# A change to a kernel

A Trainium2 kernel in raw Bass. Each change is traced through the code before it is run; then its result is given, and at the end why.

## The inputs

From the reference program:

~~~python
D_MODEL = 1024
BATCH = 1
SEQ = 256
DEPTH = 2
CHUNK = 64
N_MIXERS = 2
N_HEADS = 16
HEAD_DIM = D_MODEL // N_HEADS
IDX_HEADS = 8
IDX_DIM = 64
TOPK_MAX = 256
Q_BLOCK = 128
ATTN_SPLITS = (D_MODEL, 2 * D_MODEL, 3 * D_MODEL,
               3 * D_MODEL + IDX_HEADS * IDX_DIM,
               3 * D_MODEL + IDX_HEADS * IDX_DIM + IDX_DIM)
ATTN_PROJ = 3 * D_MODEL + IDX_HEADS * IDX_DIM + IDX_DIM + IDX_HEADS
SSM_WIDTH = D_MODEL
SSM_GROUP = 16
SSM_GROUPS = SSM_WIDTH // SSM_GROUP
SSM_STATE = 64
SSM_GROUP_BLOCK = 16
D_FF = 2816
CONV_WIDTH = 3
EPS = 1e-6
kernel_name = 'hybrid_dsa_s5_convffn_adaln'
_drawn_inputs = setup_inputs
def setup_inputs(seed: int = 0) -> dict:
    key = jax.random.key(seed)
    ks = jax.random.split(key, 24)
    f32 = jnp.float32
    n_attn = (DEPTH + 1) // 2
    n_ssm = DEPTH // 2
    G, P, GS = SSM_GROUPS, SSM_STATE, SSM_GROUP
    def nrm(k, shape, std):
        return std * jax.random.normal(k, shape, f32)
    lam_im_base = math.pi * jnp.arange(P, dtype=f32)
    return {
        'x': nrm(ks[0], (BATCH, SEQ, D_MODEL), 1.0),
        'c': nrm(ks[1], (BATCH, D_MODEL), 1.0),
        'mod_w': nrm(ks[2], (DEPTH, D_MODEL, 6 * D_MODEL), 0.5 * D_MODEL ** -0.5),
        'mod_b': nrm(ks[3], (DEPTH, 6 * D_MODEL), 0.02),
        'norm_mix_g': 1.0 + nrm(ks[4], (DEPTH, D_MODEL), 0.02),
        'norm_ffn_g': 1.0 + nrm(ks[5], (DEPTH, D_MODEL), 0.02),
        'attn_w_in': nrm(ks[6], (n_attn, D_MODEL, ATTN_PROJ), D_MODEL ** -0.5),
        'attn_w_out': nrm(ks[7], (n_attn, D_MODEL, D_MODEL), D_MODEL ** -0.5),
        'ssm_w_in': nrm(ks[8], (n_ssm, D_MODEL, SSM_WIDTH), D_MODEL ** -0.5),
        'ssm_lam_re': -0.5 + nrm(ks[9], (n_ssm, G, P), 0.01),
        'ssm_lam_im': lam_im_base + nrm(ks[10], (n_ssm, G, P), 0.01),
        'ssm_log_dt': jax.random.uniform(ks[11], (n_ssm, G), f32,
                                         minval=math.log(1e-3), maxval=math.log(1e-1)),
        'ssm_b_re': nrm(ks[12], (n_ssm, G, P, GS), (2.0 * GS) ** -0.5),
        'ssm_b_im': nrm(ks[13], (n_ssm, G, P, GS), (2.0 * GS) ** -0.5),
        'ssm_c_re': nrm(ks[14], (n_ssm, G, GS, P), 0.5),
        'ssm_c_im': nrm(ks[15], (n_ssm, G, GS, P), 0.5),
        'ssm_d': nrm(ks[16], (n_ssm, G, GS), 1.0),
        'ssm_w_glu': nrm(ks[17], (n_ssm, SSM_WIDTH, 2 * D_MODEL), SSM_WIDTH ** -0.5),
        'ffn_w_up': nrm(ks[18], (DEPTH, D_MODEL, 2 * D_FF), D_MODEL ** -0.5),
        'ffn_conv_w': nrm(ks[19], (DEPTH, CONV_WIDTH, 2 * D_FF), CONV_WIDTH ** -0.5),
        'ffn_conv_b': nrm(ks[20], (DEPTH, 2 * D_FF), 0.02),
        'ffn_w_down': nrm(ks[21], (DEPTH, D_FF, D_MODEL), D_FF ** -0.5),
        'final_g': 1.0 + nrm(ks[22], (D_MODEL,), 0.02),
    }
def setup_inputs(seed=0):
    import zlib
    import numpy as np
    out = dict(_drawn_inputs(seed))
    spreads = {}
    factors = {'norm_mix_g': 2.717,
     'norm_ffn_g': 6.643,
     'ssm_lam_re': 200.0,
     'ffn_conv_b': 7.192,
     'final_g': 24.568,
     'ssm_lam_im': 64.0,
     'ssm_log_dt': 64.0,
     'ssm_b_re': 64.0,
     'ssm_b_im': 64.0,
     'ssm_c_re': 64.0,
     'ssm_c_im': 64.0}
    for name, (base, spread) in spreads.items():
        noise = np.random.default_rng([zlib.crc32(name.encode()), seed]).standard_normal(out[name].shape)
        drawn = base * np.exp(spread * noise) if base else spread * noise
        out[name] = __import__('jax').numpy.asarray(drawn.astype(out[name].dtype))
    for name, factor in factors.items():
        out[name] = (out[name] * factor).astype(out[name].dtype)
    return out
~~~

## The kernel

This version passes the check below. Parts that the changes do not touch are left out, as marked.

~~~python
from contextlib import ExitStack
import numpy as np
import concourse.bass as bass
from concourse import mybir
from concourse.bass import ds
F32 = mybir.dt.float32
F32R = mybir.dt.float32r
ALU = mybir.AluOpType
ACT = mybir.ActivationFunctionType
AX = mybir.AxisListType
P = 128
D = 1024
KT = D // P
T = 256
HEADS, HD = 16, 64
PAIRS = HEADS // 2
IH = 8
KEEP = T // 4
FF = 2816
FT = FF // P
EPS = 1e-6
RAW, SPL = 6, 3
N_IN = 30
N_OUT = KT
N_FFN = 3 * FT
N_SIN = KT
N_GLU = 2 * KT
W_IN = 0
W_OUT = W_IN + N_IN
W_FFN0 = W_OUT + N_OUT
W_SIN = W_FFN0 + N_FFN
W_GLU = W_SIN + N_SIN
W_FFN1 = W_GLU + N_GLU
N_SLOTS = W_FFN1 + N_FFN
S_KI, S_WI, S_QI, S_Q, S_K, S_V = 0, 1, 2, 6, 14, 22
CH = 6 * D // 512
MS = 4
LCH = 4
NJ = T // LCH
PR = 32
TWO_PI = 6.283185307179586
ROUND = 12582912.0
C1, C2 = 6.28125, 0.0019350051879882812
C3 = TWO_PI - C1 - C2
NEG = -3.0e38
TAKEN = -3.3e38
MASKED = -1.0e30
PRM = ["lr", "li", "ldt", "dt", "th", "mag", "sin", "cos", "are", "aim", "cre", "cim", "rho", "frac",
       "t0", "t1", "t2", "t3"]
PRM_IN = 3
def build(nc, t):
    with ExitStack() as ctx:
        def sb(name, shape, dt=F32):
            return ctx.enter_context(nc.sbuf_tensor(name, shape, dt))
        def sem(name):
            return ctx.enter_context(nc.semaphore(name))
# ... lines 57 to 69 left out
        ident = sb("ident", [P, P])
        ones = sb("ones", [P, P])
        craw = sb("craw", [P, KT])
        cond = sb("cond", [P, KT])
        prm = sb("prm", [P, len(PRM), PR])
        conv = sb("conv", [P, 2, 4, 2 * FT])
        modc = sb("modc", [P, 2 * 48])
        modb = sb("modb", [P, 2 * 48])
        gains = sb("gains", [P, 5, KT])
# ... lines 79 to 82 left out
        jrow = sb("jrow", [P, NJ])
        slope = sb("slope", [P, HEADS])
        epsc = sb("epsc", [P, 1])
        zrow = sb("zrow", [1, 512], mybir.dt.bfloat16)
        tmp = tmp8[:].rearrange("p (k t) -> p k t", k=KT)
        def carve(cursor, n):
            a = arena[:, cursor[0]:cursor[0] + n]
            cursor[0] += n
            return a
# ... lines 92 to 107 left out
        ATT_END = cur[0]
# ... lines 109 to 137 left out
        def pr(name):
            return prm[:, PRM.index(name), :]
        acc = ctx.enter_context(nc.psum_tensor("acc", [P, 4, 512], F32))
        up = ctx.enter_context(nc.psum_tensor("up", [P, 2, 512], F32))
        gv = ctx.enter_context(nc.psum_tensor("gv", [P, 512], F32))
        misc = ctx.enter_context(nc.psum_tensor("misc", [P, 512], F32))
# ... lines 144 to 146 left out
        prm_in = sem("prm_in")
        early_in = sem("early_in")
# ... lines 149 to 151 left out
        x_in = sem("x_in")
# ... lines 153 to 157 left out
        cols_done = sem("cols_done")
        mod_col = sem("mod_col")
# ... lines 160 to 190 left out
        N_PRM, N_EARLY, N_SMALL = 2, 5, 4
        N_SSM = 4
        block = ctx.enter_context(nc.Block())
        @block.sync
        def _(sp_):
            def load_w(n, i=0, free=True):
                if free:
                    sp_.wait_ge(lo_ready, n + RAW * i - RAW + 1)
                sp_.dma_start(raw[:, n % RAW, :], t["w"][n + RAW * i, :, :]).then_inc(w_loaded[n % RAW], 16)
            def load_m(c, i=0):
                for s in range(MS):
                    if not (isinstance(c, int) and isinstance(i, int) and c + i == 0):
                        sp_.wait_ge(mod_used, (c + i - 1) * MS + s + 1)
                    sp_.dma_start(mraw[:, s, :], t["mw"][(c + i) * MS + s, :, :]).then_inc(m_loaded[s], 16)
            sp_.dma_start(craw[:], t["cond"]).then_inc(cond_in, 16)
            load_m(0)
            for s in range(3 * MS):
                sp_.dma_start(early[:, s, :], t["mw"][MS + s, :, :]).then_inc(m_early[s], 16)
            for n in range(RAW):
                load_w(n, free=False)
            for dst, name in ((conv[:], "conv"), (dcol[:], "dcol"), (slope[:], "slope"), (ndist, "ndist")):
                sp_.dma_start(dst, t[name]).then_inc(small_in, 16)
            load_m(4)
            with sp_.Fori(0, 4) as i:
                for n in range(RAW, 2 * RAW):
                    load_w(n, i)
            for n in range(W_OUT, W_OUT + RAW):
                load_w(n)
            with sp_.Fori(0, 7) as i:
                load_m(5, i)
            load_w(W_OUT + 6)
            load_w(W_OUT + 7)
            for n in range(W_FFN0, W_FFN0 + RAW):
                load_w(n)
            load_m(CH)
            with sp_.Fori(0, 9) as i:
                for n in range(W_FFN0 + RAW, W_FFN0 + 2 * RAW):
                    load_w(n, i)
                load_m(CH + 1, i)
            for n in range(W_FFN0 + 10 * RAW, W_FFN0 + 11 * RAW):
                load_w(n)
            load_m(2 * CH - 2)
            for n in range(W_SIN, W_SIN + 3):
                load_w(n)
            load_m(2 * CH - 1)
            first = W_SIN + 3
            loops = (N_SLOTS - first) // RAW
            with sp_.Fori(0, loops) as i:
                for n in range(first, first + RAW):
                    load_w(n, i)
            for n in range(first + RAW * loops, N_SLOTS):
                load_w(n)
            for m in range(KT):
                sp_.wait_ge(fin_ready, m + 1)
                sp_.dma_start(t["out"][:, m, :], tmp[:, m, :]).then_inc(out_done, 16)
            sp_.wait_ge(out_done, 16 * KT)
        @block.tensor
        def _(pe):
            def three(out, n, cols, xh, xl, first, last, skip=False):
                w_h, w_l = whi[:, n % SPL, cols:cols + P], wlo[:, n % SPL, cols:cols + P]
                pe.matmul(out, w_h, xh, start=first, stop=False, skip_group_check=skip)
                pe.matmul(out, w_h, xl, start=False, stop=False, skip_group_check=skip)
                return pe.matmul(out, w_l, xh, start=False, stop=last, skip_group_check=skip)
            def project(out, n, i=0, phase=None):
                pe.wait_ge(lo_ready, n + RAW * i + 1)
                for k in range(KT):
                    if phase is not None:
                        pe.wait_ge(act_lo, KT * phase + k + 1)
                    mm = three(out, n, k * P, hh[:, k, :], hl[:, k, :], k == 0, k == KT - 1)
                mm.then_inc(slot_used, 1)
            def gemv(c, i=0):
                if not (isinstance(i, int) and c + i == 0):
                    pe.wait_ge(gm_ready, c + i)
                for s in range(MS):
                    src = mraw[:, s, :]
                    if c == 0:
                        pe.wait_ge(m_loaded[s], 16)
                    elif c < 4:
                        src = early[:, (c - 1) * MS + s, :]
                        pe.wait_ge(m_early[(c - 1) * MS + s], 16)
                    else:
                        pe.wait_ge(m_loaded[s], 16 * (c + i - 2))
                    for kk in range(2):
                        k = 2 * s + kk
                        j = k % 4
                        mm = pe.matmul(gv[32 * j:32 * j + 1, :], cond[:, k:k + 1], src[:, kk * 512:kk * 512 + 512],
                                       start=(k < 4), stop=(k >= 4))
                    mm.then_inc(mod_used, 1)
            def columns(c, i=0):
                pe.wait_ge(gm_ready, c + i + 1)
                if not (isinstance(i, int) and c + i == 0):
                    pe.wait_ge(mod_col, c + i)
                for q in range(4):
                    mm = pe.matmul(misc[:, q:q + 1], gm[:, q * P:(q + 1) * P], ones[:, 0:1], start=True, stop=True)
                mm.then_inc(cols_done, 1)
            def open_bank(bank):
                pe.matmul(bank, zrow[:, 0:P], zrow[:], start=True, stop=True, skip_group_check=True)
            def project_two(outs, n, phase, opened=False):
                pe.wait_ge(lo_ready, n + 2)
                for k in range(KT):
                    pe.wait_ge(act_lo, KT * phase + k + 1)
                    for j in range(2):
                        mm = three(outs[j], n + j, k * P, hh[:, k, :], hl[:, k, :], k == 0 and not opened,
                                   k == KT - 1, skip=True)
                        if k == KT - 1:
                            mm.then_inc(slot_used, 1)
            def norm(n, chunks, spread):
                pe.wait_ge(gm_ready, chunks)
                for k in range(KT):
                    pe.wait_ge(sq_ready, KT * n + k + 1)
                    mm = pe.matmul(gv[32 * (k % 4):32 * (k % 4) + 1, 0:T], ones[:, 0:1], tmp[:, k, :],
                                   start=(k < 4), stop=(k >= 4))
                mm.then_inc(ssum, 1)
                pe.wait_ge(sum_row, n + 1)
                pe.wait_ge(mod_col, chunks)
                for h in range(2):
                    mm = pe.matmul(misc[:, 4 + h:5 + h], gm[:, h * P:(h + 1) * P], ones[:, 0:1], start=True, stop=True)
                mm.then_inc(csum, 1)
                for h in range(2):
                    pe.wait_ge(diag_ready, 2 * n + h + 1)
                    mm = pe.matmul(spread[:, h * P:(h + 1) * P], ones[:], diag[:, h, :], start=True, stop=True)
                mm.then_inc(rstd_ready, 1)
            pe.wait_ge(set_up, 2)
            pe.wait_ge(cond_ready, 1)
            gemv(0)
            gemv(1)
            pe.wait_ge(early_in, 16 * N_EARLY)
            columns(0)
            columns(1)
            norm(0, 2, up[:, 0, 0:T])
            gemv(2)
            gemv(3)
            columns(2)
            columns(3)
            for n in range(RAW):
                if n >= 2:
                    pe.wait_ge(qkv_ready, n - 1)
                if n == 0:
                    project_two((up[:, 0, 0:T], up[:, 1, 0:T]), 0, 0)
                elif n > 1:
                    project(up[:, n % 2, 0:T], n)
            pe.wait_ge(qkv_ready, RAW)
            for qt in range(2):
                mm = pe.transpose(misc[:, qt * P:(qt + 1) * P], qkv[:, S_WI, qt * P:(qt + 1) * P], ident[:])
            mm.then_inc(idx_done, 1)
            for step, (qt, keys) in enumerate(((1, T), (0, P))):
                if step:
                    pe.wait_ge(idx_relu, 1)
# ... lines 339 to 351 left out
            with pe.Fori(0, PAIRS // 2) as i:
                def scores(a):
                    pe.wait_ge(stage_ready, 3 * (2 * i + a + 1))
                    pe.wait_ge(act_lo, KT + 2 * i + a - 1)
                    for e in range(2):
                        r = HD * e
                        pe.matmul(acc[:, 2 * a + e, 0:T], stage[r:r + HD, a, 0, P:T], stage[r:r + HD, a, 1, :],
                                  start=True, stop=True)
                        pe.matmul(acc[:, 2 * a + e, T:T + P], stage[r:r + HD, a, 0, 0:P], stage[r:r + HD, a, 1, 0:P],
                                  start=True, stop=True)
                    for kt in range(2):
                        mm = pe.transpose(acc[:, 2 * a + kt, 384:512], stage[:, a, 2, kt * P:(kt + 1) * P], ident[:])
                    mm.then_inc(s_done, 1)
                def turn(a):
                    pe.wait_ge(p_ready, 4 * (2 * i + a + 1))
                    if a:
                        pe.wait_ge(tr_out, 2 * i + 1)
                    for e in range(2):
                        for b, src in ((0, T), (1, 0), (2, P)):
                            mm = pe.transpose(up[:, e, b * P:(b + 1) * P], sp[:, a, e, src:src + P], ident[:])
                    mm.then_inc(tr_done, 1)
                def values(a):
                    pe.wait_ge(tr_out, 2 * i + a + 1)
                    for e in range(2):
                        o = acc[HD * e:HD * e + HD, 2 * a, :]
                        pe.matmul(o[:, 0:T], vsb[:, a, 0, HD * e:HD * e + HD], pt[:, a, e, 0:T], start=True, stop=False)
                        mm = pe.matmul(o[:, P:T], vsb[:, a, 1, HD * e:HD * e + HD], pt[:, a, e, T:T + P],
                                       start=False, stop=True)
                    mm.then_inc(pv_done, 1)
                scores(0)
                scores(1)
                gemv(4, 2 * i)
                turn(0)
                columns(4, 2 * i)
                gemv(5, 2 * i)
                turn(1)
                values(0)
                columns(5, 2 * i)
                values(1)
            for m in range(KT):
                if m >= 4:
                    pe.wait_ge(x_upd, m - 3)
                project(acc[:, (m + 1) % 4, 0:T], W_OUT + m, phase=1 if m == 0 else None)
            norm(1, CH, misc[:, T:2 * T])
            def ffn_phase(layer, base, phase):
                def up_step(par, n_v, i=0):
                    project(up[:, par, 0:T], n_v, i)
                    project(up[:, par, T:2 * T], n_v + 1, i)
                def down_step(par, n, i, s, last=False):
                    pe.wait_ge(lo_ready, n + RAW * i + 1)
                    pe.wait_ge(a_lo, FT * layer + s + 1)
                    for m in range(KT):
                        mm = three(acc[:, m // 2, (m % 2) * T:(m % 2 + 1) * T], n, m * P, ah[:, par, :], al[:, par, :],
                                   False, last, skip=True)
                        if last and m % 2 and m < KT - 1:
                            mm.then_inc(fold_done, 1)
                    mm.then_inc(slot_used, 1)
                open_bank(up[:, 0, :])
                project_two((up[:, 0, 0:T], up[:, 0, T:2 * T]), base, phase, opened=True)
                up_step(1, base + 2)
                for b in range(4):
                    open_bank(acc[:, b, :])
                with pe.Fori(0, 10) as i:
                    if layer == 0:
                        gemv(CH, i)
                    for h in range(2):
                        n = base + 4 + 3 * h
                        down_step(h, n, i, 2 * i + h)
                        pe.wait_ge(conv_s, 4 * (FT * layer + 2 * i + h + 1))
                        up_step(h, n + 1, i)
                        if layer == 0 and h == 0:
                            columns(CH, i)
                if layer == 0:
                    gemv(2 * CH - 2)
                down_step(0, base + 64, 0, 20)
                if layer == 0:
                    columns(2 * CH - 2)
                    gemv(2 * CH - 1)
                down_step(1, base + 65, 0, 21, last=True)
                if layer == 0:
                    columns(2 * CH - 1)
            ffn_phase(0, W_FFN0, 2)
            norm(2, 2 * CH, misc[:, T:2 * T])
            pe.wait_ge(pw, PW_K)
            for mt in range(KT):
                for q in range(4):
                    pair = mt * 4 + q
                    for r in range(2):
                        mm = pe.matmul(up[32 * q:32 * q + 32, mt // 4, (mt % 4) * P:(mt % 4 + 1) * P],
                                       bpow[:, r, pair, LCH - 1, :], cpow[:, :, r, pair * 32:pair * 32 + 32],
                                       start=(r == 0), stop=(r == 1))
            mm.then_inc(k_done, 1)
            pe.wait_ge(mod_col, 2 * CH)
            def transpose_b(mt):
                if mt:
                    pe.wait_ge(bt_act, mt)
                    pe.wait_ge(bt_dve, mt)
                for r, bank in ((0, gv), (1, misc)):
                    for q in range(4):
                        mm = pe.transpose(bank[:, q * P:(q + 1) * P], bpow_r[:, r, (4 * mt + q) * P:(4 * mt + q + 1) * P],
                                          ident[:])
                mm.then_inc(bt_done, 1)
            def stack_u(mt):
                pe.wait_ge(u_ready, mt + 1)
                for q in range(4):
                    for l in range(LCH):
                        mm = pe.matmul(acc[32 * l:32 * l + 32, mt % 2, T + q * NJ:T + (q + 1) * NJ],
                                       ident[:, 32 * q:32 * q + 32], u[:, mt, :, l], start=True, stop=True)
                mm.then_inc(st_done, 1)
            def inject(mt):
                pe.wait_ge(bt_act, mt + 1)
                pe.wait_ge(bt_dve, mt + 1)
                pe.wait_ge(st_ready, mt + 1)
                if mt >= 2:
                    pe.wait_ge(v_read, 2 * mt - 2)
                for r in range(2):
                    for q in range(4):
                        c = (4 * mt + q) * P
                        mm = pe.matmul(acc[:, 2 + mt % 2, (2 * q + r) * NJ:(2 * q + r + 1) * NJ],
                                       bpow_r[:, r, c:c + P], ust[:, mt % 2, q, :], start=True, stop=True)
                mm.then_inc(v_done, 1)
            def lags(mt):
                if mt == 0:
                    pe.wait_ge(k_out, 4)
                if mt >= 2:
                    pe.wait_ge(yv_ready, mt - 1)
                y = up[:, mt % 2, 0:T].rearrange("p (j l) -> p j l", l=LCH)
                for lag in range(LCH):
                    pe.matmul(y[:, :, lag:LCH], kbd[:, mt, lag, :], u[:, mt, :, 0:LCH - lag],
                              start=(lag == 0), stop=False, skip_group_check=True)
# ... lines 482 to 518 left out
            pe.wait_ge(set_up, 3)
            norm(3, 2 * CH, misc[:, T:2 * T])
            ffn_phase(1, W_FFN1, 5)
            norm(4, 2 * CH, misc[:, T:2 * T])
        @block.scalar
        def _(act):
            def split_hi(n, i=0, ring=True):
                act.wait_ge(w_loaded[n % RAW], 16 * (n // RAW + 1 + i))
                if ring:
                    act.wait_ge(slot_used, n + RAW * i - SPL + 1)
                act.activation(whi[:, n % SPL, :], raw[:, n % RAW, :], ACT.Copy).then_inc(hi_ready, 1)
            def row_out(c, i=0):
                act.wait_ge(mod_used, MS * (c + i + 1))
                if not (isinstance(i, int) and c + i == 0):
                    act.wait_ge(cols_done, c + i)
                act.activation(gm[:], gv[:], ACT.Copy).then_inc(gm_ready, 1)
            def square(norm, k):
                if norm == 0:
                    if k % 2 == 0:
                        act.wait_ge(x_in, 64)
                else:
                    act.wait_ge(x_upd, KT * (norm - 1) + k + 1)
                act.activation(tmp[:, k, :], x[:, k, :], ACT.Square).then_inc(sq_ready, 1)
            def root(norm):
                act.wait_ge(ssum, norm + 1)
                act.wait_ge(cols_done, 2 if norm == 0 else CH if norm == 1 else 2 * CH)
                act.activation(gm[:, 0:T], gv[:, 0:T], ACT.Copy).then_inc(sum_row, 1)
                act.wait_ge(csum, norm + 1)
                act.activation(rt[:], misc[:, 4:6], ACT.Sqrt, scale=1.0 / D, bias=epsc[:, 0:1]).then_inc(rt_ready, 1)
            def norm_hi(norm, phase, sh):
                for k in range(KT):
                    act.wait_ge(hp_ready, KT * norm + k + 1)
                    act.activation(hh[:, k, :], tmp[:, k, :], ACT.Identity, bias=modc[:, sh + k:sh + k + 1]).then_inc(act_hi, 1)
            act.wait_ge(cond_in, 16)
            act.activation(cond[:], craw[:], ACT.Silu).then_inc(cond_ready, 1)
            act.wait_ge(prm_in, 16 * N_PRM)
            act.activation(pr("dt"), pr("ldt"), ACT.Exp).then_inc(prm_a, 1)
            act.wait_ge(prm_v, 1)
# ... lines 557 to 559 left out
            act.activation(pr("cos"), pr("t3"), ACT.Sin).then_inc(prm_a, 1)
            row_out(0)
            row_out(1)
            for k in range(KT):
                square(0, k)
            act.wait_ge(early_in, 16 * N_EARLY)
            root(0)
            row_out(2)
            act.wait_ge(prm_v, PRM_TAB)
            act.activation(tab, tab, ACT.Sin, scale=TWO_PI * (1 - 2 ** -23)).then_inc(tab_ready, 1)
            row_out(3)
            for n in range(SPL):
                split_hi(n, ring=False)
            act.wait_ge(mod_col, 4)
            norm_hi(0, 0, 8)
            for n in range(RAW):
                act.wait_ge(slot_used, n + 1)
                act.activation(qkv[:, n, :], up[:, n % 2, 0:T], ACT.Copy).then_inc(qkv_ready, 1)
                split_hi(n + SPL)
            for step, keys in enumerate((T, P)):
                act.wait_ge(idx_done, step + 2)
                if step:
                    act.wait_ge(idx_acc, 8)
                act.activation(rbuf[:, :, :, 0:keys], acc[:].rearrange("p b (h t) -> p b h t", h=2)[:, :, :, 0:keys],
                               ACT.Relu, scale=HD ** -0.5).then_inc(idx_relu, 1)
            with act.Fori(1, N_IN // RAW) as i:
# ... lines 586 to 589 left out
            with act.Fori(0, PAIRS // 2) as i:
# ... lines 591 to 597 left out
                def turned(a):
                    act.wait_ge(tr_done, 2 * i + a + 1)
                    act.activation(pt[:, a, :, :], up[:, :, 0:384], ACT.Copy).then_inc(tr_out, 1)
                def out_hi(a):
                    act.wait_ge(pv_done, 2 * i + a + 1)
                    act.activation(hh_f[:, ds((2 * i + a) * T, T)], acc[:, 2 * a, 0:T], ACT.Copy).then_inc(act_hi, 1)
                row_out(4, 2 * i)
                turned(0)
                row_out(5, 2 * i)
                turned(1)
                out_hi(0)
                out_hi(1)
            for m in range(KT):
                square(1, m)
                split_hi(W_OUT + m + SPL)
            root(1)
            norm_hi(1, 2, 24)
            def ffn_phase(layer, base):
                def chain_a(par, s, need):
                    act.wait_ge(slot_used, need)
                    for e in range(2):
                        act.activation(cb[:, par, e, :], up[:, par, e * T:(e + 1) * T], ACT.Identity,
                                       scale=conv[:, layer, 2, ds(s + e * FT, 1)],
                                       bias=conv[:, layer, 3, ds(s + e * FT, 1)]).then_inc(tap, 1)
                def chain_b(par, s, cnt, down_used=None):
                    act.wait_ge(conv_s, 4 * (cnt + 1))
                    act.activation(sg[:, par, :], cb[:, par, 1, :], ACT.Silu).then_inc(sg_ready, 1)
                    act.wait_ge(am, cnt + 1)
                    if down_used is not None:
                        act.wait_ge(slot_used, down_used)
                    act.activation(ah[:, par, :], ab[:, par, :], ACT.Copy).then_inc(a_hi, 1)
                off = FT * layer
                chain_a(0, 0, base + 2)
                split_hi(base + 3)
                chain_b(0, 0, off)
                split_hi(base + 4)
                split_hi(base + 5)
                with act.Fori(0, 10) as i:
                    for h in range(2):
                        par = 1 - h
                        chain_a(par, 2 * i + 1 + h, base + 4 + 3 * h + RAW * i)
                        if layer == 0 and h == 0:
                            row_out(CH, i)
                        split_hi(base + 6 + 3 * h, i)
                        chain_b(par, 2 * i + 1 + h, off + 2 * i + 1 + h, base + 2 + 3 * h + RAW * i)
                        split_hi(base + 7 + 3 * h, i)
                        split_hi(base + 8 + 3 * h, i)
                chain_a(1, FT - 1, base + 64)
                if layer == 0:
                    row_out(2 * CH - 2)
                chain_b(1, FT - 1, off + FT - 1, base + 62)
                if layer == 0:
                    split_hi(base + 66)
                    row_out(2 * CH - 1)
                    split_hi(base + 67)
            act.wait_ge(small_in, 16 * N_SMALL)
            ffn_phase(0, W_FFN0)
            for k in range(KT):
                square(2, k)
            root(2)
# ... lines 658 to 666 left out
            def gelu(mt):
                act.wait_ge(yv_ready, mt + 1)
                act.activation(yg[:, mt, :], yv[:, mt % 2, :], ACT.Gelu_apprx_tanh).then_inc(yg_ready, 1)
            def hi(mt):
                act.wait_ge(yg_ready, mt + 1)
                act.activation(hh[:, mt, :], yg[:, mt, :], ACT.Copy).then_inc(act_hi, 1)
# ... lines 673 to 708 left out
        def _(dve):
            def split_lo(n, i=0):
                dve.wait_ge(hi_ready, n + RAW * i + 1)
                dve.tensor_tensor(wlo[:, n % SPL, :], raw[:, n % RAW, :], whi[:, n % SPL, :].bitcast(F32),
                                  ALU.subtract).then_inc(lo_ready, 1)
            def col_out(c, i=0):
                dve.wait_ge(cols_done, c + i + 1)
                dve.tensor_tensor(modc[:, ds(4 * (c + i), 4)], misc[:, 0:4], modb[:, ds(4 * (c + i), 4)],
                                  ALU.add).then_inc(mod_col, 1)
            def scale_columns(norm, sc):
                dve.wait_ge(mod_col, (sc + 8) // 4)
                dve.scalar_tensor_tensor(amul[:, norm, :], modc[:, sc:sc + KT], 1.0, gains[:, norm, :],
                                         ALU.add, ALU.mult).then_inc(amul_ready, 1)
            def normalise(norm):
                dve.wait_ge(rt_ready, norm + 1)
                dve.reciprocal(rt[:], rt[:]).then_inc(ri_norm, 1)
                dve.wait_ge(ri_norm, norm + 1)
                for h in range(2):
                    dve.tensor_scalar(diag[:, h, :], ident[:], rt[:, h:h + 1], None, ALU.mult).then_inc(diag_ready, 1)
            def scaled(norm, k, spread=misc[:, T:2 * T]):
                dve.scalar_tensor_tensor(tmp[:, k, :], x[:, k, :], amul[:, norm, k:k + 1], spread,
                                         ALU.mult, ALU.mult).then_inc(hp_ready, 1)
            def low_in(k, phase, sh):
                dve.wait_ge(act_hi, KT * phase + k + 1)
                dve.scalar_tensor_tensor(hl[:, k, :], tmp[:, k, :], modc[:, sh + k:sh + k + 1],
                                         hh[:, k, :].bitcast(F32), ALU.add, ALU.subtract).then_inc(act_lo, 1)
            def norm_out(norm, phase, sh):
                dve.wait_ge(amul_ready, norm + 1)
                dve.wait_ge(rstd_ready, norm + 1)
                scaled(norm, 0)
                scaled(norm, 1)
                for k in range(KT):
                    low_in(k, phase, sh)
                    if k + 2 < KT:
                        scaled(norm, k + 2)
# ... lines 744 to 746 left out
            def step(ins):
                ins.then_inc(prm_v, 1)
                np_[0] += 1
                dve.wait_ge(prm_v, np_[0])
# ... lines 751 to 790 left out
            step(dve.tensor_tensor(ang, pr("frac").unsqueeze(2).broadcast_to(shape),
                                   jrow[:].unsqueeze(1).broadcast_to(shape), ALU.mult))
            step(dve.tensor_scalar(tsin, ffn[:], ROUND, -ROUND, ALU.add, ALU.add))
            dve.wait_ge(early_in, 16 * N_EARLY)
            col_out(0)
            step(dve.tensor_tensor(tsin, ffn[:], tsin, ALU.subtract))
            col_out(1)
            scale_columns(0, 0)
            step(dve.tensor_scalar(ffn[:], ffn[:], 0.25, None, ALU.add))
# ... lines 800 to 805 left out
            for k in range(KT):
                scaled(0, k, up[:, 0, 0:T])
            col_out(2)
            col_out(3)
            split_lo(0)
            split_lo(1)
            for k in range(KT):
                low_in(k, 0, 8)
                if k == 3:
                    split_lo(2)
            for n in range(RAW):
                split_lo(n + SPL)
            dve.wait_ge(idx_done, 1)
            dve.tensor_scalar(wit, misc[:, 0:T].rearrange("p (q n) -> p q n", q=2)[:, :, 0:IH], float(IH) ** -0.5, None,
                              ALU.mult).then_inc(wit_ready, 1)
            dve.wait_ge(wit_ready, 1)
            for step, (qt, keys, off) in enumerate(((1, T, 0), (0, P, T))):
                dve.wait_ge(idx_relu, step + 1)
                for h in range(IH):
                    r = rbuf[:, h % 4, h // 4, 0:keys]
                    out = scr[:, off:off + keys]
                    if h == 0:
                        dve.tensor_scalar(out, r, wit[:, qt, h:h + 1], None, ALU.mult).then_inc(idx_acc, 1)
                    else:
                        dve.wait_ge(idx_acc, step * 8 + h)
                        dve.scalar_tensor_tensor(out, r, wit[:, qt, h:h + 1], out, ALU.mult, ALU.add).then_inc(idx_acc, 1)
# ... lines 832 to 850 left out
            with dve.Fori(0, PAIRS // 2) as i:
# ... lines 852 to 867 left out
                    dve.wait_ge(ri_ready, 2 * i + a + 1)
                    for e in range(2):
                        dve.tensor_scalar(sp[:, a, e, 0:T], sp[:, a, e, 0:T], ri[:, a, e:e + 1], None,
                                          ALU.mult).then_inc(p_ready, 1)
                        dve.tensor_scalar(sp[:, a, e, T:T + P], sp[:, a, e, T:T + P], ri[:, a, 2 + e:3 + e], None,
                                          ALU.mult).then_inc(p_ready, 1)
                col_out(4, 2 * i)
                for a in range(2):
                    if a == 1:
                        col_out(5, 2 * i)
                    dve.wait_ge(act_hi, KT + 2 * i + a + 1)
                    dve.tensor_tensor(hl_f[:, ds((2 * i + a) * T, T)], acc[:, 2 * a, 0:T],
                                      hh_f[:, ds((2 * i + a) * T, T)].bitcast(F32), ALU.subtract).then_inc(act_lo, 1)
            scale_columns(1, 32)
            dve.wait_ge(mod_col, CH)
            def residual(psum, k, gate):
                dve.scalar_tensor_tensor(x[:, k, :], psum, modc[:, gate + k:gate + k + 1], x[:, k, :],
                                         ALU.mult, ALU.add).then_inc(x_upd, 1)
# ... lines 886 to 893 left out
            def ffn_phase(layer, base):
                def conv_rest(par, s, cnt):
                    dve.wait_ge(tap, 2 * (cnt + 1))
                    for back in range(2):
                        for e in range(2):
                            if back:
                                dve.wait_ge(conv_s, 4 * cnt + e + 1)
                            w = conv[:, layer, 1 - back, ds(s + e * FT, 1)]
                            dve.scalar_tensor_tensor(cb[:, par, e, 1 + back:T], up[:, par, e * T:e * T + T - 1 - back], w,
                                                     cb[:, par, e, 1 + back:T], ALU.mult, ALU.add).then_inc(conv_s, 1)
                def gate(par, cnt):
                    dve.wait_ge(sg_ready, cnt + 1)
                    dve.tensor_tensor(ab[:, par, :], sg[:, par, :], cb[:, par, 0, :], ALU.mult).then_inc(am, 1)
                def low(par, cnt):
                    dve.wait_ge(a_hi, cnt + 1)
                    dve.tensor_tensor(al[:, par, :], ab[:, par, :], ah[:, par, :].bitcast(F32),
                                      ALU.subtract).then_inc(a_lo, 1)
                off = FT * layer
                conv_rest(0, 0, off)
                split_lo(base + 3)
                gate(0, off)
                low(0, off)
                split_lo(base + 4)
                split_lo(base + 5)
                with dve.Fori(0, 10) as i:
                    for h in range(2):
                        par = 1 - h
                        cnt = off + 2 * i + 1 + h
                        conv_rest(par, 2 * i + 1 + h, cnt)
                        split_lo(base + 6 + 3 * h, i)
                        gate(par, cnt)
                        low(par, cnt)
                        if layer == 0 and h == 1:
                            col_out(CH, i)
                        split_lo(base + 7 + 3 * h, i)
                        split_lo(base + 8 + 3 * h, i)
                conv_rest(1, FT - 1, off + FT - 1)
                gate(1, off + FT - 1)
                low(1, off + FT - 1)
                if layer == 0:
                    col_out(2 * CH - 2)
                    split_lo(base + 66)
                    split_lo(base + 67)
                for k in range(KT):
                    if k < KT - 2:
                        dve.wait_ge(fold_done, 3 * layer + k // 2 + 1)
                    else:
                        dve.wait_ge(slot_used, base + N_FFN)
                    residual(acc[:, k // 2, (k % 2) * T:(k % 2 + 1) * T], k, 48 * layer + 40)
            ffn_phase(0, W_FFN0)
            col_out(2 * CH - 1)
            scale_columns(2, 48)
            scale_columns(3, 48 + 32)
            normalise(2)
            split_lo(W_SIN + 2)
            norm_out(2, 3, 56)
            dve.wait_ge(k_done, 1)
# ... lines 951 to 977 left out
            def skip(mt):
                dve.wait_ge(y_done, mt + 1)
                if mt >= 2:
                    dve.wait_ge(yg_ready, mt - 1)
                dve.scalar_tensor_tensor(yv[:, mt % 2, :], ffn[:, mt * T:(mt + 1) * T], dcol[:, mt:mt + 1],
                                         up[:, mt % 2, 0:T], ALU.mult, ALU.add).then_inc(yv_ready, 1)
            def low(mt):
                dve.wait_ge(act_hi, 4 * KT + mt + 1)
                dve.tensor_tensor(hl[:, mt, :], yg[:, mt, :], hh[:, mt, :].bitcast(F32),
                                  ALU.subtract).then_inc(act_lo, 1)
            for m in range(KT + 2):
                if m < KT:
                    split_lo(W_SIN + m + SPL)
                    dve.wait_ge(bt_done, m + 1)
                    dve.tensor_copy(bpow_r[:, 1, m * 512:(m + 1) * 512], misc[:]).then_inc(bt_dve, 1)
                if 1 <= m <= KT:
                    turn_in(m - 1)
# ... lines 995 to 1012 left out
            dve.wait_ge(rstd_ready, 5)
            for k in range(KT):
                dve.scalar_tensor_tensor(tmp[:, k, :], x[:, k, :], gains[:, 4, k:k + 1], misc[:, T:2 * T],
                                         ALU.mult, ALU.mult).then_inc(fin_ready, 1)
        @block.gpsimd
        def _(pool):
            for dst, name in ((prm[:, 0:PRM_IN, :], "prm"), (jrow[:], "jrow")):
                pool.dma_start(dst, t[name]).then_inc(prm_in, 16)
            for dst, name in ((modb[:], "modb"), (ones[:], "ones"), (ident[:], "ident"), (gains[:], "gains"),
                              (epsc[:], "epsc")):
                pool.dma_start(dst, t[name]).then_inc(early_in, 16)
            for k in range(0, KT, 2):
                pool.dma_start(x[:, k:k + 2, :], t["x"][:, k:k + 2, :]).then_inc(x_in, 16)
            pool.wait_ge(qkv_ready, N_IN)
            for a in range(2):
                for j, s in enumerate((S_Q, S_K, S_V)):
                    pool.tensor_copy(stage[:, a, j, :], qkv[:, s + a, :]).then_inc(stage_ready, 1)
            with pool.Fori(1, PAIRS // 2) as i:
                for a in range(2):
# ... lines 1032 to 1035 left out
            def step(ins):
                ins.then_inc(pw, 1)
                cnt[0] += 1
                pool.wait_ge(pw, cnt[0])
            def wide(name):
                return pr(name).unsqueeze(2).broadcast_to([P, PR, 32])
            def w3(a):
                return a.rearrange("p (n c) -> p n c", c=32)
            def b_at(k):
                return bpow[:, :, :, LCH - 1 - k, :]
            def c_at(k):
                return cpow[:, k].rearrange("p r (n c) -> p r n c", c=32)
            def times(dst, src, re, im, minus_im):
                ops = (ALU.subtract, ALU.add) if not minus_im else (ALU.add, ALU.subtract)
                step(pool.tensor_tensor(w3(t1), src[:, 0], wide(re), ALU.mult))
                step(pool.tensor_tensor(w3(t2), src[:, 1], wide(im), ALU.mult))
                step(pool.tensor_tensor(dst[:, 0], w3(t1), w3(t2), ops[0]))
                step(pool.tensor_tensor(w3(t1), src[:, 1], wide(re), ALU.mult))
                step(pool.tensor_tensor(w3(t2), src[:, 0], wide(im), ALU.mult))
                step(pool.tensor_tensor(dst[:, 1], w3(t1), w3(t2), ops[1]))
            pool.wait_ge(act_lo, 16)
            for ri_, name in ((0, "b_re"), (1, "b_im")):
# ... lines 1058 to 1068 left out
            assert cnt[0] == PW_K
            pool.wait_ge(mod_used, 2 * CH * MS)
            pool.memset(mraw[:].rearrange("p a b -> p (a b)"), 0.0).then_inc(kz, 1)
            pool.wait_ge(k_done, 1)
# ... lines 1073 to 1090 left out
PRM_SIN = 18
PRM_STEPS = 35
PRM_TAB = PRM_STEPS + 6
PW_K = 4 * 6 + 1 + 3 * 6
PW_ALL = PW_K + 6
def _weights(a):
    k, m = a.shape
    return a.reshape(k // P, P, m // P, P).transpose(2, 1, 0, 3).reshape(m // P, P, k * P // P)
def _ffn_weights(up, down):
    u, d = _weights(up), down.reshape(FT, P, D)
    order = [u[0], u[FT], u[1], u[FT + 1]]
    for s in range(2, FT):
        order += [d[s - 2], u[s], u[FT + s]]
    return order + [d[FT - 2], d[FT - 1]]
def _columns(a):
    a = a.reshape(*a.shape[:-1], a.shape[-1] // P, P)
    return np.moveaxis(a, -1, 0)
def _pairs(a):
    return a.reshape(PR, 2, 64).transpose(1, 2, 0).reshape(P, PR)
def _blocks(a):
    out = np.zeros((2, 64, PR, 2, 16), a.dtype)
    v = a.reshape(PR, 2, 64, 16)
    for g in range(2):
        out[g, :, :, g, :] = v[:, g].transpose(1, 0, 2)
    return out.reshape(P, 1024)
# ... lines 1116 to 1158 left out
def kernel(**inputs):
# ... lines 1160 to 1164 left out
    for name, a in layout(given).items():
        a = np.ascontiguousarray(a)
        arrays[f"in_{name}"] = a
        tensors[name] = nc.dram_tensor(f"in_{name}", a.shape, mybir.dt.from_np(a.dtype), kind="ExternalInput").ap()
    tensors["out"] = nc.dram_tensor("out_0", (P, KT, T), F32, kind="ExternalOutput").ap()
# ... lines 1170 to 1174 left out
~~~

## The check

Each version is built for the chip and then run in the instruction-level simulator with its race detector on. The run must end, and the outputs must be finite and agree with the reference within bounds. A version can fail by a data race, a semaphore race, a deadlock, NaN or inf, wrong values, a read of memory that it has not written, or a refusal by the build. The simulator fills memory that was never written with NaN and refuses most reads of bytes that still belong to an earlier tile.

## Change 1, to the kernel above

~~~diff
--- before.py
+++ after.py
@@ -35,6 +35,7 @@
 S_KI, S_WI, S_QI, S_Q, S_K, S_V = 0, 1, 2, 6, 14, 22
 CH = 6 * D // 512
 MS = 4
+C_PROJ, C_ATT, C_FFN = 4, 6, 14
 LCH = 4
 NJ = T // LCH
 PR = 32
@@ -203,7 +204,14 @@
                         sp_.wait_ge(mod_used, (c + i - 1) * MS + s + 1)
                     sp_.dma_start(mraw[:, s, :], t["mw"][(c + i) * MS + s, :, :]).then_inc(m_loaded[s], 16)
             sp_.dma_start(craw[:], t["cond"]).then_inc(cond_in, 16)
+            for dst, name in ((prm[:, 0:PRM_IN, :], "prm"), (jrow[:], "jrow")):
+                sp_.dma_start(dst, t[name]).then_inc(prm_in, 16)
             load_m(0)
+            for dst, name in ((modb[:], "modb"), (ones[:], "ones"), (ident[:], "ident"), (gains[:], "gains"),
+                              (epsc[:], "epsc")):
+                sp_.dma_start(dst, t[name]).then_inc(early_in, 16)
+            for k in range(0, KT, 2):
+                sp_.dma_start(x[:, k:k + 2, :], t["x"][:, k:k + 2, :]).then_inc(x_in, 16)
             for s in range(3 * MS):
                 sp_.dma_start(early[:, s, :], t["mw"][MS + s, :, :]).then_inc(m_early[s], 16)
             for n in range(RAW):
@@ -211,28 +219,28 @@
             for dst, name in ((conv[:], "conv"), (dcol[:], "dcol"), (slope[:], "slope"), (ndist, "ndist")):
                 sp_.dma_start(dst, t[name]).then_inc(small_in, 16)
             load_m(4)
+            load_m(5)
             with sp_.Fori(0, 4) as i:
                 for n in range(RAW, 2 * RAW):
                     load_w(n, i)
+            load_m(C_ATT)
             for n in range(W_OUT, W_OUT + RAW):
                 load_w(n)
             with sp_.Fori(0, 7) as i:
-                load_m(5, i)
+                load_m(C_ATT + 1, i)
             load_w(W_OUT + 6)
             load_w(W_OUT + 7)
             for n in range(W_FFN0, W_FFN0 + RAW):
                 load_w(n)
-            load_m(CH)
+            load_m(C_FFN)
             with sp_.Fori(0, 9) as i:
                 for n in range(W_FFN0 + RAW, W_FFN0 + 2 * RAW):
                     load_w(n, i)
-                load_m(CH + 1, i)
+                load_m(C_FFN + 1, i)
             for n in range(W_FFN0 + 10 * RAW, W_FFN0 + 11 * RAW):
                 load_w(n)
-            load_m(2 * CH - 2)
             for n in range(W_SIN, W_SIN + 3):
                 load_w(n)
-            load_m(2 * CH - 1)
             first = W_SIN + 3
             loops = (N_SLOTS - first) // RAW
             with sp_.Fori(0, loops) as i:
@@ -329,6 +337,12 @@
                     project_two((up[:, 0, 0:T], up[:, 1, 0:T]), 0, 0)
                 elif n > 1:
                     project(up[:, n % 2, 0:T], n)
+                if n in (3, 5):
+                    gemv(C_PROJ + n // 4)
+                if n == 4:
+                    columns(C_PROJ)
+            columns(C_PROJ + 1)
+            pe.wait_ge(mod_col, C_ATT)
             pe.wait_ge(qkv_ready, RAW)
             for qt in range(2):
                 mm = pe.transpose(misc[:, qt * P:(qt + 1) * P], qkv[:, S_WI, qt * P:(qt + 1) * P], ident[:])
@@ -380,19 +394,19 @@
                     mm.then_inc(pv_done, 1)
                 scores(0)
                 scores(1)
-                gemv(4, 2 * i)
+                gemv(C_ATT, 2 * i)
                 turn(0)
-                columns(4, 2 * i)
-                gemv(5, 2 * i)
+                columns(C_ATT, 2 * i)
+                gemv(C_ATT + 1, 2 * i)
                 turn(1)
                 values(0)
-                columns(5, 2 * i)
+                columns(C_ATT + 1, 2 * i)
                 values(1)
             for m in range(KT):
                 if m >= 4:
                     pe.wait_ge(x_upd, m - 3)
                 project(acc[:, (m + 1) % 4, 0:T], W_OUT + m, phase=1 if m == 0 else None)
-            norm(1, CH, misc[:, T:2 * T])
+            norm(1, C_FFN, misc[:, T:2 * T])
             def ffn_phase(layer, base, phase):
                 def up_step(par, n_v, i=0):
                     project(up[:, par, 0:T], n_v, i)
@@ -413,25 +427,17 @@
                     open_bank(acc[:, b, :])
                 with pe.Fori(0, 10) as i:
                     if layer == 0:
-                        gemv(CH, i)
+                        gemv(C_FFN, i)
                     for h in range(2):
                         n = base + 4 + 3 * h
                         down_step(h, n, i, 2 * i + h)
                         pe.wait_ge(conv_s, 4 * (FT * layer + 2 * i + h + 1))
                         up_step(h, n + 1, i)
                         if layer == 0 and h == 0:
-                            columns(CH, i)
-                if layer == 0:
-                    gemv(2 * CH - 2)
+                            columns(C_FFN, i)
                 down_step(0, base + 64, 0, 20)
-                if layer == 0:
-                    columns(2 * CH - 2)
-                    gemv(2 * CH - 1)
                 down_step(1, base + 65, 0, 21, last=True)
-                if layer == 0:
-                    columns(2 * CH - 1)
             ffn_phase(0, W_FFN0, 2)
-            norm(2, 2 * CH, misc[:, T:2 * T])
             pe.wait_ge(pw, PW_K)
             for mt in range(KT):
                 for q in range(4):
@@ -441,7 +447,7 @@
                                        bpow[:, r, pair, LCH - 1, :], cpow[:, :, r, pair * 32:pair * 32 + 32],
                                        start=(r == 0), stop=(r == 1))
             mm.then_inc(k_done, 1)
-            pe.wait_ge(mod_col, 2 * CH)
+            norm(2, 2 * CH, misc[:, T:2 * T])
             def transpose_b(mt):
                 if mt:
                     pe.wait_ge(bt_act, mt)
@@ -541,7 +547,7 @@
                 act.activation(tmp[:, k, :], x[:, k, :], ACT.Square).then_inc(sq_ready, 1)
             def root(norm):
                 act.wait_ge(ssum, norm + 1)
-                act.wait_ge(cols_done, 2 if norm == 0 else CH if norm == 1 else 2 * CH)
+                act.wait_ge(cols_done, 2 if norm == 0 else C_FFN if norm == 1 else 2 * CH)
                 act.activation(gm[:, 0:T], gv[:, 0:T], ACT.Copy).then_inc(sum_row, 1)
                 act.wait_ge(csum, norm + 1)
                 act.activation(rt[:], misc[:, 4:6], ACT.Sqrt, scale=1.0 / D, bias=epsc[:, 0:1]).then_inc(rt_ready, 1)
@@ -576,6 +582,8 @@
                 act.wait_ge(slot_used, n + 1)
                 act.activation(qkv[:, n, :], up[:, n % 2, 0:T], ACT.Copy).then_inc(qkv_ready, 1)
                 split_hi(n + SPL)
+                if n in (3, 5):
+                    row_out(C_PROJ + n // 4)
             for step, keys in enumerate((T, P)):
                 act.wait_ge(idx_done, step + 2)
                 if step:
@@ -601,9 +609,9 @@
                 def out_hi(a):
                     act.wait_ge(pv_done, 2 * i + a + 1)
                     act.activation(hh_f[:, ds((2 * i + a) * T, T)], acc[:, 2 * a, 0:T], ACT.Copy).then_inc(act_hi, 1)
-                row_out(4, 2 * i)
+                row_out(C_ATT, 2 * i)
                 turned(0)
-                row_out(5, 2 * i)
+                row_out(C_ATT + 1, 2 * i)
                 turned(1)
                 out_hi(0)
                 out_hi(1)
@@ -637,18 +645,15 @@
                         par = 1 - h
                         chain_a(par, 2 * i + 1 + h, base + 4 + 3 * h + RAW * i)
                         if layer == 0 and h == 0:
-                            row_out(CH, i)
+                            row_out(C_FFN, i)
                         split_hi(base + 6 + 3 * h, i)
                         chain_b(par, 2 * i + 1 + h, off + 2 * i + 1 + h, base + 2 + 3 * h + RAW * i)
                         split_hi(base + 7 + 3 * h, i)
                         split_hi(base + 8 + 3 * h, i)
                 chain_a(1, FT - 1, base + 64)
-                if layer == 0:
-                    row_out(2 * CH - 2)
                 chain_b(1, FT - 1, off + FT - 1, base + 62)
                 if layer == 0:
                     split_hi(base + 66)
-                    row_out(2 * CH - 1)
                     split_hi(base + 67)
             act.wait_ge(small_in, 16 * N_SMALL)
             ffn_phase(0, W_FFN0)
@@ -815,6 +820,9 @@
                     split_lo(2)
             for n in range(RAW):
                 split_lo(n + SPL)
+                if n == 4:
+                    col_out(C_PROJ)
+            col_out(C_PROJ + 1)
             dve.wait_ge(idx_done, 1)
             dve.tensor_scalar(wit, misc[:, 0:T].rearrange("p (q n) -> p q n", q=2)[:, :, 0:IH], float(IH) ** -0.5, None,
                               ALU.mult).then_inc(wit_ready, 1)
@@ -871,10 +879,10 @@
                                           ALU.mult).then_inc(p_ready, 1)
                         dve.tensor_scalar(sp[:, a, e, T:T + P], sp[:, a, e, T:T + P], ri[:, a, 2 + e:3 + e], None,
                                           ALU.mult).then_inc(p_ready, 1)
-                col_out(4, 2 * i)
+                col_out(C_ATT, 2 * i)
                 for a in range(2):
                     if a == 1:
-                        col_out(5, 2 * i)
+                        col_out(C_ATT + 1, 2 * i)
                     dve.wait_ge(act_hi, KT + 2 * i + a + 1)
                     dve.tensor_tensor(hl_f[:, ds((2 * i + a) * T, T)], acc[:, 2 * a, 0:T],
                                       hh_f[:, ds((2 * i + a) * T, T)].bitcast(F32), ALU.subtract).then_inc(act_lo, 1)
@@ -924,14 +932,13 @@
                         gate(par, cnt)
                         low(par, cnt)
                         if layer == 0 and h == 1:
-                            col_out(CH, i)
+                            col_out(C_FFN, i)
                         split_lo(base + 7 + 3 * h, i)
                         split_lo(base + 8 + 3 * h, i)
                 conv_rest(1, FT - 1, off + FT - 1)
                 gate(1, off + FT - 1)
                 low(1, off + FT - 1)
                 if layer == 0:
-                    col_out(2 * CH - 2)
                     split_lo(base + 66)
                     split_lo(base + 67)
                 for k in range(KT):
@@ -941,7 +948,6 @@
                         dve.wait_ge(slot_used, base + N_FFN)
                     residual(acc[:, k // 2, (k % 2) * T:(k % 2 + 1) * T], k, 48 * layer + 40)
             ffn_phase(0, W_FFN0)
-            col_out(2 * CH - 1)
             scale_columns(2, 48)
             scale_columns(3, 48 + 32)
             normalise(2)
@@ -1016,13 +1022,6 @@
                                          ALU.mult, ALU.mult).then_inc(fin_ready, 1)
         @block.gpsimd
         def _(pool):
-            for dst, name in ((prm[:, 0:PRM_IN, :], "prm"), (jrow[:], "jrow")):
-                pool.dma_start(dst, t[name]).then_inc(prm_in, 16)
-            for dst, name in ((modb[:], "modb"), (ones[:], "ones"), (ident[:], "ident"), (gains[:], "gains"),
-                              (epsc[:], "epsc")):
-                pool.dma_start(dst, t[name]).then_inc(early_in, 16)
-            for k in range(0, KT, 2):
-                pool.dma_start(x[:, k:k + 2, :], t["x"][:, k:k + 2, :]).then_inc(x_in, 16)
             pool.wait_ge(qkv_ready, N_IN)
             for a in range(2):
                 for j, s in enumerate((S_Q, S_K, S_V)):
~~~

### Trace

1. Hunks in order.
- Constants: `C_PROJ, C_ATT, C_FFN = 4, 6, 14`.
- Sync head: nine pool DMAs (prm, jrow, modb, ones, ident, gains, epsc, x) move to the SP queue, on prm_in, early_in and x_in.
- Sync body: `load_m(5)` is added before the weight loop; then `load_m(6)`, 7..13, 14 and 15..23. Two tail loads go.
- PE projection: gemv(4), gemv(5), columns(4), columns(5) and a mod_col wait (gv, misc, gm).
- PE attention: base chunk 4/5 becomes 6/7; norm(1) takes 14.
- PE FFN: base 12 becomes 14; tail gemv/columns go. norm(2) moves behind the K matmuls, and the wait on mod_col 24 goes.
- ACT: root(1) takes 14; row_out(4), row_out(5) added; bases shift; two tail row_outs go.
- DVE: col_out(4), col_out(5) added; bases shift; two tail col_outs go.
- Pool: the nine DMAs leave.

2. Is each of the 2*CH = 24 chunks done once on each engine? Early 0..3; projection 4, 5; attention, i = 0..3, 6+2i and 7+2i, so 6..13; FFN, i = 0..9, 14..23. PE, ACT and DVE use the same bases. Sync loads 0, three early chunks, 4, 5, 6, then 7+i for i in 0..6 (7..13), 14, then 15+i for i in 0..8 (15..23). Every chunk appears once.

3. Does the DMA count match `pe.wait_ge(m_loaded[s], 16 * (c + i - 2))`? Chunk 4 is the second load of slot s: 32. Chunk 5 the third: 48. Chunk 6: 64. Chunk 14: 192, from loads 0, 4..14, which is 12. Chunk 23: 336, 21 loads. Each reload waits `mod_used` for chunk c-1, slot s, so two loads of one slot are never in flight on one semaphore. The full-multiple rule for DMA semaphores in the Trainium skill's DMA page is kept.

4. Can `load_m(5)` block sync in a cycle? It waits mod_used 17..20, from gemv(4), before weight 6 is loaded. gemv(4) follows project(3), which needs lo_ready 4 and qkv_ready 2. Weights 0..5 are issued earlier without waits. split_hi(3) comes at ACT n=0 after slot_used 1, and DVE runs split_lo(3) at n=0. gemv(4) also wants gm_ready 4, which row_out(3) gave. No term needs weight 6.

5. Rest of the projection handshake.
- ACT n=3: qkv 3, split_hi(6) (weight 6, issued after load_m(5); slot_used 4), then row_out(4) on mod_used 20 and cols_done 4. gm_ready becomes 5.
- PE n=4: qkv_ready 3 came at ACT n=2; project(4) needs lo_ready 5, from split_lo(4). columns(4) then waits gm_ready 5 and mod_col 4.
- ACT n=4: slot_used 5, split_hi(7). DVE n=4: split_lo(7), then col_out(4) on cols_done 5.
- PE n=5: project(5) needs lo_ready 6, already earlier in DVE order; gemv(5) has gm_ready 5.
- ACT n=5: slot_used 6, split_hi(8), row_out(5) on mod_used 24 and cols_done 5.
- PE columns(5): gm_ready 6, mod_col 5. DVE split_lo(8), col_out(5).
PE then waits mod_col 6. No engine waits on something behind it.

6. Do gv, gm or misc collide there? gemv(5) writes gv after gm_ready 5, when row_out(4) has read it. row_out(5) rewrites gm after cols_done 5. columns(5) rewrites misc after mod_col 5. The index transposes write misc[:, 0:256] next, in the bank that col_out(5) reads: closed by `pe.wait_ge(mod_col, C_ATT)`. Each output is in a bank other than up, so reads of up by ACT are not affected. gv rows 0/32/64/96 use the same accumulation pattern: k<4 starts, k>=4 adds in that quadrant.

7. Attention, i=0: gemv(6) waits gm_ready 6; row_out(6) waits mod_used 28 and cols_done 6; columns(6) waits mod_col 6; col_out(6) cols_done 7. Last trip: gemv(13), row_out(13), columns(13), col_out(13), after which gm_ready, cols_done and mod_col are 14. Does sync reach load_m(6) in time? It lies behind weights 6..29, whose free waits end at lo_ready 24, all projection work before attention. load_m(7+i) then waits gemv(6+i), in attention order; W_OUT's first six weights precede it and need lo_ready up to 30. No cycle.

8. norm(1, 14): gm_ready 14 before gv; root(1) waits cols_done 14 before rewriting gm; csum columns wait mod_col 14. DVE still has `dve.wait_ge(mod_col, CH)`, 12. It covers modc 0..47, all that layer 0's gates and shifts (up to column 47) need. The later col_outs write columns 48..95, which do not overlap.

9. FFN, i=0: gemv(14) needs gm_ready 14; norm(1) had waited sum_row, so gv is free. row_out(14) waits cols_done 14 and follows root's csum wait. columns(14) writes misc after project_two waited act_lo 24, so the spread reads in `scaled` are over. Middle, i=4: gemv(18), sync load_m(18) waits gemv(17). Last, i=9: chunk 23 with col_out(23) at h=1. Sync finishes load 23 at i=8, waiting gemv(22), which PE issues at the start of its i=8, needing only weights already requested. Removing the tail leaves slot_used and split_hi(base+66/67) counts unchanged, since gemv increments mod_used only.

10. Consumers of later chunks: scale_columns(2, 48) waits 14, scale_columns(3, 80) waits 22; pool's memset of mraw waits mod_used 96, reached by gemv(23). norm(2, 24) waits gm_ready 24 and mod_col 24.

11. K before norm(2): could K overwrite live `up`? The last down step waits a_lo 22, which follows chain_a, conv_rest, chain_b, gate and low of step 21; all reads of up are over. norm(2) itself touches gv and misc. Could PE hang at `pe.wait_ge(pw, PW_K)`? Pool's `assert cnt[0] == PW_K` precedes its mod_used and k_done waits, and its printed gate is act_lo 16; nothing printed there wants norm(2). DVE waits k_done after norm_out(2), so the new order only sets it earlier. A reader that took k_done as proof of norm(2) could sit in left-out pool or ACT lines; not visible.

12. transpose_b(0) writes gv and misc and now comes nearer to norm(2). Is DVE still reading misc[:, T:2T]? The removed mod_col 24 wait is repeated inside norm(2), and neither it nor the pw wait ever ordered DVE's spread reads. What orders them is the call sequence, which is left out; W_SIN's projection needs act_lo 32 there. The root read of gv is closed by sum_row, and of misc 4:6 through rt_ready and diag_ready.

13. Moved DMAs: is HWDGE legal? The Trainium skill's DMA page ties casts and accumulation to GpSimd; ident, ones, prm, modb, gains, epsc and jrow are F32 plain copies; x's declaration is left out, but it is an elementwise residual, with no cast visible. Counts are still 2*16, 5*16 and 64, waited in full. None is behind a sync wait, since load_m(0) has none and the first waiting load is load_m(4).

14. Weighing: no fault found in the printed lines. The riskiest new access is the index transposes into misc after col_out(5), closed by the mod_col 6 wait; next is K writing up ahead of norm(2), closed by a_lo 22. Residual doubt lies in left-out users of k_done. The forecast is a pass.

Verdict before the run: it passes the check (chance of passing: 87 in 100).

### Result

The version passed the check.

## Why change 1 passed

A near version deadlocked:

~~~text
DeadlockException: Deadlock detected!
simulate(): machine quiescent with 17 timeline(s) still parked — deadlock:
  core 0 I-107: parked on SemWait { wait: SyncWait { sync_type: semaphore, id: 135, ant_name: Some("mod_used"), wait_mode: sem_ge_imm, wait_value: Some(21), wait_reg: None }, receive_overhead_ns: 0 }
  core 0 I-3541: parked on SemWait { wait: SyncWait { sync_type: semaphore, id: 122, ant_name: Some("w_loaded0"), wait_mode: sem_ge_imm, wait_value: Some(32), wait_reg: None }, receive_overhead_ns: 4 }
[cut]
~~~

From that version to this one:

~~~diff
--- before.py
+++ after.py
@@ -221,8 +221,8 @@
             load_m(4)
             load_m(5)
-            load_m(6)
             with sp_.Fori(0, 4) as i:
                 for n in range(RAW, 2 * RAW):
                     load_w(n, i)
+            load_m(C_ATT)
             for n in range(W_OUT, W_OUT + RAW):
                 load_w(n)
~~~

The build could most easily have broken where sync serves two consumers from one in-order queue. `load_m(6)` waits for `mod_used` 21 to 24, given by gemv(5). gemv(5) stands behind `columns(C_PROJ)`, which needs gm_ready 5 from row_out(4). ACT issues row_out(4) after `split_hi(n + SPL)` at n=3, which is split_hi(6) and waits `w_loaded[0]` at 32, the arrival of weight 6. So weight 6 must be requested before `load_m(6)`. The position of `load_m(C_ATT)`, after the `Fori(0, 4)` weight loop, ensures that.

The near version put `load_m(6)` ahead of that loop. Its message shows a park on `mod_used` 21 and one on `w_loaded0` 32. By the code these are very likely sync at slot 0 of chunk 6 and ACT in split_hi(6); the message does not name the engines. The cycle is sync, PE, ACT, sync.

`load_m(5)` may stay ahead of the loop, because it waits only for gemv(4), which needs no weight after the first six. The rule is the code's: a queue that waits in order must not wait for work that needs a later load of its own.

The trace in hindsight. The forecast was right. Steps 4, 5 and 7 decided it: step 4 showed that no term in the wait of `load_m(5)` needs weight 6, step 5 put row_out(4) after split_hi(6), and step 7 placed `load_m(6)` behind weights 6..29. The recounts hold: 17..20 for `load_m(5)`, 48 for chunk 5, 336 for chunk 23, free waits ending at 24. Step 1 miscounts the moved DMAs: it says nine, but the diff moves eleven, two on prm_in, five on early_in and four of x on x_in, as the counts in step 13 imply; the slip does not touch the verdict. Step 14 ranked the misc transposes as riskiest and did not name the chunk 6 load, whose earlier place deadlocks.

Steps 11 to 13 leaned on left-out lines: other users of k_done, the call order around norm(2), and x's declaration. The pass settles those doubts for the simulator only; the chip is not run.

To carry over. When prefetches are hoisted on an in-order load queue, check for each hoisted load that the work freeing its buffer needs no load queued after it, following the waits through every engine, as chunk 5 allowed here and chunk 6 did not.
